# A change to a kernel

A Trainium2 kernel in raw Bass. Each change is traced through the code before it is run; then its result is given, and at the end why.

## The inputs

From the reference program:

~~~python
D_MODEL = 2048
BATCH = 1
SEQ = 256
DEPTH = 1
CHUNK = 64
PLE_DIM = 256
EPS = 1e-6
ATT_HEAD_DIM = 64
ATT_WIDTH = D_MODEL // 2
ATT_HEADS = ATT_WIDTH // ATT_HEAD_DIM
BAND_CHUNKS = 9
MAX_REL_DIST = 256
GLA_HEADS = 4
GLA_WIDTH = D_MODEL // 2
GLA_DV = GLA_WIDTH // GLA_HEADS
GLA_KEY_WIDTH = GLA_WIDTH // 2
GLA_DK = GLA_KEY_WIDTH // GLA_HEADS
GLA_GATE_RANK = 16
GLA_GATE_TAU = 16.0
MIX_WIDTH = ATT_WIDTH + GLA_WIDTH
IN_SPLITS = (ATT_WIDTH, ATT_WIDTH, ATT_WIDTH,
             GLA_KEY_WIDTH, GLA_KEY_WIDTH,
             GLA_WIDTH, GLA_WIDTH,
             GLA_GATE_RANK)
IN_PROJ_WIDTH = sum(IN_SPLITS)
D_FF = 5632
CONV_WIDTH = 3
HEAD_DIM = 64
A_Q_HEADS = 16
A_KV_HEADS = 4
A_GROUP = A_Q_HEADS // A_KV_HEADS
WINDOW = 128
B_HEADS = 16
BLOCK = 128
D_FF_2 = ((8 * D_MODEL // 3 + 255) // 256) * 256
A_Q_W = A_Q_HEADS * HEAD_DIM
A_KV_W = A_KV_HEADS * HEAD_DIM
B_W = B_HEADS * HEAD_DIM
IN_WIDTH = sum(IN_SPLITS_2)
_drawn_inputs = setup_inputs
def setup_inputs(seed=0):
    out = dict(first_inputs(seed))
    for name, value in second_inputs(seed + 1).items():
        if name != "x":
            out[name + "_2"] = value
    return out
def setup_inputs(seed=0):
    import zlib
    import numpy as np
    out = dict(_drawn_inputs(seed))
    spreads = {}
    factors = {'b_ffn_conv': 3.537,
     'norm_ple_w': 6.219,
     'norm_mix_g_2': 5.25,
     'sink_logits_2': 34.841,
     'norm_ffn_g_2': 4.071,
     'norm_final_g_2': 7.633}
    for name, (base, spread) in spreads.items():
        noise = np.random.default_rng([zlib.crc32(name.encode()), seed]).standard_normal(out[name].shape)
        drawn = base * np.exp(spread * noise) if base else spread * noise
        out[name] = __import__('jax').numpy.asarray(drawn.astype(out[name].dtype))
    for name, factor in factors.items():
        out[name] = (out[name] * factor).astype(out[name].dtype)
    return out
~~~

## The kernel

This version passes the check below. Parts that the changes do not touch are left out, as marked.

~~~python
from contextlib import ExitStack
import concourse.bass as bass
from concourse import mybir
F32 = mybir.dt.float32
F32R = mybir.dt.float32r
ACT = mybir.ActivationFunctionType
ALU = mybir.AluOpType
AXX = mybir.AxisListType.X
P = 128
T = 256
TB = T // P
D = 2048
KT = D // P
NT = 512
EPS = 1e-6
RING = 4
CHUNK_KT = 2
HD = 64
# ... lines 19 to 24 left out
GLA_DV = 256
GLA_KW = GLA_HEADS * GLA_DK
GLA_W = GLA_HEADS * GLA_DV
RANK = 16
TAU = 16.0
LOOK = 64
# ... lines 31 to 36 left out
FF = 5632
FKT = FF // P
# ... lines 39 to 54 left out
C_DOWN2 = C_UP2 + 2 * FF // NT * 8
C_END = C_DOWN2 + D // NT * FKT // 2
# ... lines 57 to 66 left out
A_DOWN2 = (A_UP2[0] + 11, A_UP2[1] + 11)
# ... lines 68 to 76 left out
N_IN1, N_F1, N_PLE, N_END1, N_IN2, N_F2, N_END2 = range(7)
QG_COL, KG_COL, VG_COL = 0, GLA_KW, 2 * GLA_KW
# ... lines 79 to 106 left out
def pair(v, p):
    return v[p] if isinstance(v, tuple) else v
def two_blocks_kernel(nc, x, p, norm_mix_w, w_in, rel_bias, w_gate_up, b_gate, gla_norm_w, w_out, norm_ffn_w,
# ... lines 110 to 112 left out
    with ctx:
        def sem(name):
            return ctx.enter_context(nc.semaphore(name))
        place = [nc.sbuf_base + (-nc.sbuf_base) % 64]
        def sb(name, shape, dt=F32, at=None):
            size = 4
            for n in shape[1:]:
                size *= n
            size += -size % 64
            if at is None:
                at = place[0]
                place[0] += size
            else:
                ends.append(at + size)
# ... lines 127 to 133 stand in the diff
        place[0] += -place[0] % 2048
        X = sb("X", [P, TB, D])
        stationary = place[0]
        AH = sb("AH", [P, KT, T], F32R)
        AL = sb("AL", [P, KT, T], F32R)
        WR = sb("WR", [P, RING, CHUNK_KT, NT])
        WH = sb("WH", [P, RING, CHUNK_KT, NT], F32R)
        WL = sb("WL", [P, RING, CHUNK_KT, NT], F32R)
        junk = sb("junk", [P, NT])
# ... lines 143 to 149 left out
        inv = sb("inv", [P, 7, TB])
        base = place[0] + (-place[0]) % 512
# ... lines 152 to 159 left out
        LA = sb("LA", [P, TB, GLA_KW], at=late_b)
# ... lines 161 to 172 left out
        QD = sb("QD", [P, GLA_HEADS, T], at=o2 + 8192)
        KI = sb("KI", [P, GLA_HEADS, T], at=o2 + 12288)
        ST = sb("ST", [P, 3, GLA_HEADS, GLA_DV], at=o2 + 16384)
        WGH = sb("WGH", [P, KT * RANK + P - RANK], F32R, at=o2 + 28672)
        WGL = sb("WGL", [P, KT * RANK + P - RANK], F32R, at=o2 + 30208)
# ... lines 178 to 193 left out
        BH = sb("BH", [P, FKT, T], F32R, at=base)
        BL = sb("BL", [P, FKT, T], F32R, at=base + FKT * T * 4)
# ... lines 196 to 203 left out
        fw2 = sb("fw2", [P, D], at=o3)
# ... lines 205 to 235 left out
        acc = ctx.enter_context(nc.psum_tensor("acc", [P, 2, TB, NT], F32))
        tp = ctx.enter_context(nc.psum_tensor("tp", [P, 4, NT], F32))
        def acc_bank(n):
            return acc[:, n // 2, n % 2, :]
        w_loaded = [sem(f"w_loaded{s}") for s in range(RING)]
        hi_done, lo_done, chunk_used = sem("hi_done"), sem("lo_done"), sem("chunk_used")
        acc_free = [sem("acc_free0"), sem("acc_free1")]
        turned, turned_hi, turned_lo = sem("turned"), sem("turned_hi"), sem("turned_lo")
        x_in = [sem(f"x_in{n}") for n in range(KT // CHUNK_KT)]
        x_scaled, squared, sums, mean, root, inv_ready = (
            sem("x_scaled"), sem("squared"), sem("sums"), sem("mean"), sem("root"), sem("inv_ready"))
        norm_first, norms_in, convs_in, masks, mask_step = sem("norm_first"), sem("norms_in"), sem("convs_in"), sem("masks"), sem("mask_step")
        bias_in, bias_masked = sem("bias_in"), sem("bias_masked")
        qk_turned, qk_copied, qk_copied_v = sem("qk_turned"), sem("qk_copied"), sem("qk_copied_v")
        s_full, s_read, s_max, s_neg, e_done, pt_full, pt_copied = (
            sem("s_full"), sem("s_read"), sem("s_max"), sem("s_neg"), sem("e_done"), sem("pt_full"),
            sem("pt_copied"))
        p_scaled = sem("p_scaled")
        rec_done = sem("rec_done")
        gate_in, gate_pad, gate_hi, gate_lo, gate_pe, gate_v = (
            sem("gate_in"), sem("gate_pad"), sem("gate_hi"), sem("gate_lo"), sem("gate_pe"), sem("gate_v"))
        gla_in, logit_full, logit_step, softplus, la_done = (
            sem("gla_in"), sem("logit_full"), sem("logit_step"), sem("softplus"), sem("la_done"))
        end_full, cum_full, end_exp, cum_exp, ke_done = (
            sem("end_full"), sem("cum_full"), sem("end_exp"), sem("cum_exp"), sem("ke_done"))
        g_turned, qk_decayed, upd_full, state_done = (
            sem("g_turned"), sem("qk_decayed"), sem("upd_full"), sem("state_done"))
        at_full, at_zero, at_copied, at_masked = sem("at_full"), sem("at_zero"), sem("at_copied"), sem("at_masked")
        og_full, og_squared, og_mean, og_root, og_inv, og_read, og_read_a, yg_done = (
            sem("og_full"), sem("og_squared"), sem("og_mean"), sem("og_root"), sem("og_inv"), sem("og_read"),
            sem("og_read_a"), sem("yg_done"))
        p_in, vec_turned, vec_ready = sem("p_in"), sem("vec_turned"), sem("vec_ready")
        u_turned, c_init, tap1, conv_done, gelu_done, h_ready, h_hi, h_lo = (
            sem("u_turned"), sem("c_init"), sem("tap1"), sem("conv_done"), sem("gelu_done"),
            sem("h_ready"), sem("h_hi"), sem("h_lo"))
        hb_turned, hb_hi, hb_lo, g_mul = sem("hb_turned"), sem("hb_hi"), sem("hb_lo"), sem("g_mul")
        fw_in, sk_in, kd_done, sink_set = sem("fw_in"), sem("sk_in"), sem("kd_done"), sem("sink_set")
        o_full, o_hi, o_lo = sem("o_full"), sem("o_hi"), sem("o_lo")
        z_full, m_done, z_read, ez_done, ln_done, sp_done, arg_full, a_done, stick_pv = (
            sem("z_full"), sem("m_done"), sem("z_read"), sem("ez_done"), sem("ln_done"), sem("sp_done"),
            sem("arg_full"), sem("a_done"), sem("stick_pv"))
        def slices_of(count):
            return lambda n: (acc_free[n % 2], pair(count, n % 2) + n // 2 + 1)
        def slices_scaled(first):
            return lambda n: (x_scaled, first + n + 1)
        masks_r = sem("masks_r")
        m_ready = sem("m_ready")
        weighted, scaled_act, scaled_dve = sem("weighted"), sem("scaled_act"), sem("scaled_dve")
# ... lines 284 to 290 stand in the diff
        def wide(v, shape):
            return v.to_broadcast(shape)
        def rows(w, kt, cols):
            return w[kt * P:(kt + CHUNK_KT) * P, cols].rearrange("(a p) n -> p a n", p=P)
        def by_row(v):
            return v.rearrange("(k p) -> k p", p=P)
        @block.sync
        def _(sp):
            def load(w, kt, cols, base, j, it=None, per=0):
                n = base + j
                first = it is None and n < RING
                at = n if it is None else n + per * it
                if not first:
                    sp.wait_ge(hi_done, at - RING + 1)
                    sp.wait_ge(lo_done, at - RING + 1)
                sp.dma_start(WR[:, n % RING], rows(w, kt, cols)).then_inc(w_loaded[n % RING], 16)
            def tile(w, col, nk, base, j0, it=None, per=0, kt0=0):
                for q in range(nk // CHUNK_KT):
                    load(w, kt0 + CHUNK_KT * q, bass.ds(col, NT), base, j0 + q, it, per)
            def plain(w, base, n0, n1):
                with sp.Fori(n0, n1) as n:
                    tile(w, n * NT, KT, base, 0, n, 8)
            sp.dma_start(norm_rows[0:KT, :], by_row(norm_mix_w)).then_inc(norm_first, 16)
            for n in range(KT // CHUNK_KT):
                cols = slice(n * T, (n + 1) * T)
                sp.dma_start(X[:, :, cols], x[:, cols].rearrange("(a p) n -> p a n", p=P)).then_inc(x_in[n], 16)
                load(w_in, CHUNK_KT * n, slice(QG1, QG1 + NT), C_IN1, n)
            def queries_and_keys(n, i):
                for q in range(KT // CHUNK_KT):
                    j = C_IN1 + 8 * n + q
                    sp.wait_ge(hi_done, j - RING + 1)
                    sp.wait_ge(lo_done, j - RING + 1)
                    for t, col in enumerate((QA1, KA1)):
                        cols = slice(col + i * (NT // 2), col + (i + 1) * (NT // 2))
                        sp.dma_start(WR[:, j % RING, :, t * (NT // 2):(t + 1) * (NT // 2)],
                                     rows(w_in, CHUNK_KT * q, cols)).then_inc(w_loaded[j % RING], 16)
# ... lines 327 to 334 left out
            with sp.Fori(0, FF // NT) as n:
                tile(w_up, n * NT, KT, C_UP1, 0, n, 16)
                tile(w_up, n * NT + FF, KT, C_UP1, 8, n, 16)
            with sp.Fori(0, D // NT // 2) as n:
                for half in range(2):
                    tile(w_down, n * (2 * NT) + half * NT, FKT, C_DOWN1, half * FKT // 2, n, FKT)
# ... lines 341 to 343 left out
            plain(w_in2, C_IN2, 0, 8704 // NT)
            with sp.Fori(0, D // NT) as n:
                tile(w_bra, n * NT, KT // 2, C_BR, 0, n, 8)
                tile(w_brb, n * NT, KT // 2, C_BR, 4, n, 8)
            plain(w_out2, C_OUT2, 0, D // NT)
            with sp.Fori(0, FF // NT) as n:
                tile(w_up2, n * NT, KT, C_UP2, 0, n, 16)
                tile(w_up2, n * NT + FF, KT, C_UP2, 8, n, 16)
# ... lines 352 to 362 stand in the diff
            pool.wait_ge(mask_step, 1)
            pool.affine_select(out=ident[:], in_=ident[:], compare_op=ALU.not_equal, fill=1.0, base=0,
                               pattern=[[-1, P]], channel_multiplier=1).then_inc(masks, 1)
            for n, w in enumerate((norm_ffn_w, norm_ple_w, norm_mix_g2, norm_ffn_g2, final_w)):
                pool.dma_start(norm_rows[(n + 1) * KT:(n + 2) * KT, :], by_row(w)).then_inc(norms_in, 16)
            pool.dma_start(norm_rows[6 * KT:, :], by_row(gla_norm_w)).then_inc(norms_in, 16)
            for tap in range(3):
                pool.dma_start(conv_rows[:, tap], by_row(w_conv[tap])).then_inc(convs_in, 16)
# ... lines 371 to 388 left out
            pool.wait_ge(chunk_used, 3)
# ... lines 390 to 392 left out
            pool.wait_ge(chunk_used, 20)
# ... lines 394 to 404 left out
            pool.wait_ge(chunk_used, C_PROJ)
# ... lines 406 to 414 left out
                               pattern=[[1, 2 * P]], channel_multiplier=-1).then_inc(kd_done, 1)
            pool.wait_ge(acc_free[0], A_IN2 + 2)
            for tb in range(TB):
                for twin in range(2):
                    pool.tensor_copy(KD[:, tb, :, twin, :], PQ[:, tb, KA2:KA2 + KV_HEADS * HD]
                                     .rearrange("p (g d) -> p g d", d=HD)).then_inc(kd_done, 1)
            pool.wait_ge(hb_lo, 2 * (FF // NT))
# ... lines 422 to 446 stand in the diff
                for g in gs:
                    n = group + g
                    if every:
                        pe.wait_ge(*ready(g))
                    elif ready is not None and g % 2 == 0:
                        pe.wait_ge(*ready(g // 2))
                    if n >= 4:
                        pe.wait_ge(turned_lo, n - 3)
                    for k in range(2):
                        for tb in range(TB):
                            mm = pe.transpose(tp[:, n % 4, k * T + tb * P:k * T + (tb + 1) * P],
                                              src(2 * g + k, tb), ident[:])
                    mm.then_inc(turned, 1)
            def x_cols(kt, tb):
                return X[:, tb, kt * P:(kt + 1) * P]
            def turn_ahead(src, group, ready, q0):
                def go(q):
                    if q0 <= q < q0 + 4:
                        turn(src, group, [q - q0], ready)
                return go
            def turned_tile(src, group, H, L, nk, base, a, count, ready=None, ahead=False, also=None):
                if not ahead:
                    turn(src, group, range(4), ready)
                def rest(q):
                    if also is not None:
                        also(q)
                    if q < 4 and nk == KT:
                        turn(src, group, [4 + q], ready)
# ... lines 475 to 484 stand in the diff
                    tile(H, L, KT, base, 8 * n, n % 2, pair(count, n % 2) + n // 2,
                         between=after if n == D // NT - 1 else None)
            def half(h):
                return slice((h % 2) * HD, (h % 2 + 1) * HD)
            def scores(p, g, Q, K, k_at):
                for a, b, c in ((0, P, P), (P, T, T)):
                    for h in (2 * p, 2 * p + 1):
                        o = tp[:, banks(p)[h % 2], a:a + c]
                        mm = pe.matmul(o, Q[half(h), p, a:b], K[half(h), k_at(h), 0:c], start=True, stop=True)
                        if a:
                            mm.then_inc(s_full, 1)
            def turn_weights(p, g, B, extra=0):
                pe.wait_ge(p_scaled, 2 * g + 2)
                for h in range(2):
                    for b in range(3):
                        col = b * P + (extra if b else 0)
                        mm = pe.transpose(tp[:, banks(p)[h], b * P:(b + 1) * P], B[:, h, col:col + P], ident[:])
                    mm.then_inc(pt_full, 1)
            def weigh(p, B, v_of):
                o = tp[:, banks(p)[0], :]
                for kb in range(TB):
                    for h in range(2):
                        mm = pe.matmul(o[half(h), kb * P:T], v_of(2 * p + h, kb), B[:, h, kb * T:kb * T + T - kb * P],
                                       start=(kb == 0), stop=(kb == 1), skip_group_check=True)
                mm.then_inc(o_full, 1)
# ... lines 510 to 512 left out
            def turn_convs(q):
# ... lines 514 to 520 left out
                for n in range(4):
                    mm = pe.transpose(acc_bank(2)[:, n * 2 * FKT:(n + 1) * 2 * FKT], conv_rows[:, n, :],
                                      ident[0:2 * FKT, 0:2 * FKT])
                mm.then_inc(vec_turned, 1)
# ... lines 525 to 532 left out
            def turn_four(m, block_of, bank):
                for b in range(4):
                    mm = pe.transpose(tp[:, bank, b * P:(b + 1) * P], block_of(b // TB, b % TB), ident[:])
                mm.then_inc(qk_turned, 1)
# ... lines 537 to 541 left out
            def gate_logits():
                pe.wait_ge(gate_lo, 1)
                for k in range(KT):
                    cols = slice(k * RANK, k * RANK + P)
                    pe.matmul(tp[:, 0, 0:T], WGH[:, cols], AH[:, k], start=(k == 0), stop=False)
                    pe.matmul(tp[:, 0, 0:T], WGH[:, cols], AL[:, k], start=False, stop=False)
                    mm = pe.matmul(tp[:, 0, 0:T], WGL[:, cols], AH[:, k], start=False, stop=(k == KT - 1))
                mm.then_inc(gate_pe, 1)
            def gla_slot(s):
                if s == GATE_SLOT:
                    gate_logits()
                elif s == UP_SLOT:
                    pe.wait_ge(gate_v, 1)
                    pe.wait_ge(gla_in, 32)
                    for tb in range(TB):
                        mm = pe.matmul(tp[:, 2 + tb, :], glT[:, tb * P:(tb + 1) * P], wgu[:], start=True, stop=True)
                    mm.then_inc(logit_full, 1)
                elif s == DECAY_SLOT:
                    pe.wait_ge(masks, 6)
                    pe.wait_ge(la_done, 1)
                    for tb in range(TB):
                        mm = pe.matmul(tp[:, tb, :], tri_gt[:], LA[:, tb, :], start=True, stop=True)
                    mm.then_inc(end_full, 1)
                elif s == DECAY_SLOT + 1:
                    for tb in range(TB):
                        for h in range(GLA_HEADS):
                            mm = pe.matmul(tp[:, 2 + h // 2, (h % 2) * T + tb * P:(h % 2) * T + (tb + 1) * P],
                                           LA[:, tb, h * P:(h + 1) * P], tri_le[:], start=True, stop=True)
                    mm.then_inc(cum_full, 1)
                elif GTURN_SLOT <= s < GTURN_SLOT + GLA_HEADS:
# ... lines 572 to 576 left out
                    for m, col in enumerate((QG_COL, KG_COL)):
                        for tb in range(TB):
                            mm = pe.transpose(tp[:, h, m * T + tb * P:m * T + (tb + 1) * P],
                                              P1[:, tb, col + h * P:col + (h + 1) * P], ident[:])
                    mm.then_inc(g_turned, 1)
                elif s in (STATE_SLOT, STATE_SLOT + 1):
# ... lines 583 to 586 left out
                    for h in range(2 * (s - STATE_SLOT), 2 * (s - STATE_SLOT) + 2):
                        for c in range(2):
                            rows_c = slice(c * LOOK, (c + 1) * LOOK)
                            mm = pe.matmul(tp[:, 2 * c + h // 2, (h % 2) * GLA_DV:(h % 2 + 1) * GLA_DV],
# ... lines 591 to 593 left out
                    mm.then_inc(upd_full, 1)
                elif s == STATE_SLOT + 3:
                    pe.wait_ge(state_done, GLA_HEADS)
                    for h in range(GLA_HEADS):
                        mm = pe.matmul(tp[:, h // 2, (h % 2) * GLA_DV:(h % 2 + 1) * GLA_DV],
# ... lines 599 to 602 left out
                elif s == ATTN_SLOT:
                    pe.wait_ge(state_done, 2 * GLA_HEADS)
                    for tb in range(TB):
                        for h in range(GLA_HEADS):
                            cols = slice(tb * P, (tb + 1) * P)
                            mm = pe.matmul(tp[:, 2 + tb, h * P:(h + 1) * P], KI[:, h, cols], QD[:, h, cols],
                                           start=True, stop=True)
                    mm.then_inc(at_full, 1)
                elif OUT_SLOT <= s < OUT_SLOT + 4:
# ... lines 612 to 615 left out
                    for h in range(2 * hs, 2 * hs + 2):
# ... lines 617 to 620 left out
                        for half_ in range(2):
# ... lines 622 to 624 left out
                            mm = pe.matmul(o[half_ * LOOK:(half_ + 1) * LOOK, :],
# ... lines 626 to 658 left out
            for n in range(1, GATE1 // NT):
                tile(AH, AL, KT, C_IN1 + 8 * n, 0, n % 2, A_IN1 + n // 2,
                     between=lambda q: in1_slot(8 * n + q))
# ... lines 662 to 664 left out
            def turn_u(a, it, first):
                def go(q):
# ... lines 667 to 671 left out
                    for fb in range(4):
                        for tb in range(TB):
                            mm = pe.transpose(tp[:, 2 * a + fb // 2, (fb % 2) * T + tb * P:(fb % 2) * T + (tb + 1) * P],
# ... lines 675 to 695 left out
            for n in range(D // NT):
                tile(BH, BL, FKT, C_DOWN1, n * FKT // 2, n % 2, A_DOWN1 + n // 2,
                     between={0: last_u, D // NT - 1: turn_p}.get(n))
# ... lines 699 to 780 left out
            for n in range(W_TILE, S_TILE):
                tile(XH, XL, KT, C_IN2, 8 * n, n % 2, A_IN2 + n // 2,
                     between=lambda q: window_slot(8 * (n - W_TILE) + q))
            for n in range(S_TILE, IN2_TILES):
                tile(XH, XL, KT, C_IN2, 8 * n, n % 2, A_IN2 + n // 2,
                     between=lambda q: stick_slot(8 * (n - S_TILE) + q))
# ... lines 787 to 798 left out
            tile(AH, AL, KT // 2, C_BR + 8 * n, 4, 1, A_BR[1] + n, kt0=KT // 2,
                 between=turn_ahead(m_cols, G_M2, slices_merged, 0))
            four_tiles(m_cols, G_M2, MH, ML, C_OUT2, A_OUT2, slices_merged, ahead=True,
                       after=turn_ahead(x_cols, G_F2, slices_of(A_OUT2), 2))
            def turn_h(it, first):
                def go(q):
# ... lines 805 to 807 left out
                    if not first:
                        pe.wait_ge(hb_lo, 2 * it)
                    for fb in range(4):
                        for tb in range(TB):
                            mm = pe.transpose(tp[:, fb // 2, (fb % 2) * T + tb * P:(fb % 2) * T + (tb + 1) * P],
                                              HB[:, tb, fb * P:(fb + 1) * P], ident[:])
                        if fb % 2:
                            mm.then_inc(hb_turned, 1)
# ... lines 816 to 818 left out
            tile(AH, AL, KT, C_UP2, 16, 0, A_UP2[0] + 1, between=turn_h(0, True))
            tile(AH, AL, KT, C_UP2, 24, 1, A_UP2[1] + 1)
            with pe.Fori(2, FF // NT) as i:
                tile(AH, AL, KT, C_UP2, 0, 0, A_UP2[0], i, 16, between=turn_h(i - 1, False))
                tile(AH, AL, KT, C_UP2, 8, 1, A_UP2[1], i, 16)
            def last_h(q):
                turn_h(FF // NT - 1, False)(q)
                if q == (FKT - 4) // CHUNK_KT - 1:
                    pe.wait_ge(hb_lo, 2 * (FF // NT))
# ... lines 828 to 834 stand in the diff
                for j in js:
                    n = base + j
                    if n >= C_END:
                        continue
                    at = n if it is None else n + per * it
                    act.wait_ge(w_loaded[n % RING], 16 * landed(n) if it is None
                                else 16 * landed(n) + 16 * (per // RING) * it)
                    if it is not None or n >= RING:
                        act.wait_ge(chunk_used, at - RING + 1)
                    act.activation(WH[:, n % RING], WR[:, n % RING], ACT.Copy).then_inc(hi_done, 1)
            def turn(H, group, gs, w=None):
                for g in gs:
                    n = group + g
                    act.wait_ge(turned, n + 1)
                    if w is None:
                        last = act.activation(H[:, 2 * g:2 * g + 2, :].rearrange("p a t -> p (a t)"), tp[:, n % 4, :],
                                              ACT.Copy)
                    else:
                        for k in range(2):
                            last = act.activation(H[:, 2 * g + k, :], tp[:, n % 4, k * T:(k + 1) * T], ACT.Copy,
                                                  scale=gain(w, 2 * g + k))
                    last.then_inc(turned_hi, 1)
# ... lines 857 to 862 stand in the diff
                        k = 8 * norm + 2 * n + tb
                        if k:
                            act.wait_ge(squared, k)
                        act.activation(junk[:], X[:, tb, n * NT:(n + 1) * NT], ACT.Square,
                                       accum_out=ss[:, tb, n:n + 1]).then_inc(squared, 1)
            def sqrt_of(norm):
                act.wait_ge(mean, norm + 1)
                act.activation(sroot[:], smean[:], ACT.Sqrt).then_inc(root, 1)
            def hi_and_turn(base, j0, H, group, gs, w=None):
                for g in gs:
                    hi(base, [j0 + g - gs[0]])
                    turn(H, group, [g], w)
            def start(base, H, group, w, ready, norm, done=0):
                for n in range(4):
                    hi_and_turn(base, 4 + n, H, group, [4 + n], w)
                    if n >= done:
                        squares(ready, norm, [n])
                if done:
                    hi(base, [8])
                sqrt_of(norm)
            def plain(base, n_it, per=16):
# ... lines 884 to 896 left out
            def exps(n, h, S, B, M, R, extra=0):
# ... lines 898 to 901 left out
                act.activation(B[:, n % 2, 0:mid], S[:, n % 2, 0:mid], ACT.Exp, bias=M[:, h, 0:1],
                               accum_out=R[:, h, 0:1])
                act.activation(B[:, n % 2, mid:3 * P + 2 * extra], S[:, n % 2, mid:3 * P + 2 * extra], ACT.Exp,
                               bias=M[:, h, 1:2], accum_out=R[:, h, 1:2]).then_inc(e_done, 1)
            def copy_weights(p, g, B):
                for h in range(2):
# ... lines 908 to 910 left out
                    act.activation(B[:, h, :], tp[:, banks(p)[h], 0:3 * P], ACT.Copy).then_inc(pt_copied, 1)
            def out_hi(H, kt, p, g):
                act.wait_ge(o_full, g + 1)
                act.activation(H[:, kt, :], tp[:, banks(p)[0], 0:T], ACT.Copy).then_inc(o_hi, 1)
            def copy_pair(Q, K, m, p, bank):
                if m % 2 == 0:
                    act.wait_ge(qk_turned, m + 1)
                    act.activation(Q[:, p, :], tp[:, bank, 0:T], ACT.Copy, scale=HD ** -0.5)
                    act.activation(K[:, p, :], tp[:, bank, T:2 * T], ACT.Copy).then_inc(qk_copied, 1)
            def gla_slot(s):
                if s == GATE_SLOT - 3:
                    act.wait_ge(masks, 6)
                    act.activation(ident_r[:], ident[:], ACT.Copy)
                    act.activation(mask_r[:], neg_mask[:], ACT.Copy).then_inc(masks_r, 1)
                elif s == GATE_SLOT - 2:
                    act.wait_ge(gate_in, 16)
                    act.wait_ge(gate_pad, 1)
                    act.activation(WGH[:, 0:KT * RANK], WG[:].rearrange("p k n -> p (k n)"), ACT.Copy).then_inc(gate_hi, 1)
# ... lines 929 to 959 left out
                elif OUT_SLOT <= s < OUT_SLOT + 4:
                    tb, hs = divmod(s - OUT_SLOT, 2)
                    act.wait_ge(og_full, s - OUT_SLOT + 1)
                    for h in range(2 * hs, 2 * hs + 2):
# ... lines 964 to 966 left out
                        act.activation(junk[:, 0:GLA_DV], tp[:, 2 * tb + hs, (h % 2) * GLA_DV:(h % 2 + 1) * GLA_DV],
                                       ACT.Square, accum_out=osq[:, tb, h:h + 1]).then_inc(og_squared, 1)
# ... lines 969 to 971 left out
                elif s in (ROOT_SLOT, ROOT_SLOT + 1):
                    hs = s - ROOT_SLOT
                    act.wait_ge(og_inv, 1)
                    for h in range(2 * hs, 2 * hs + 2):
                        last = act.activation(P1[:, 1, VG_COL + h * GLA_DV:VG_COL + (h + 1) * GLA_DV],
                                              tp[:, 2 + hs, (h % 2) * GLA_DV:(h % 2 + 1) * GLA_DV], ACT.Copy,
                                              scale=oiv[:, 1, h:h + 1])
# ... lines 979 to 1082 left out
            def copy_window(q):
                m = PAIRS + q
                if q in (0, 2):
                    act.wait_ge(qk_turned, m + 1)
                    act.activation(QT2[:, 2 * q:2 * q + 2, :].rearrange("p a t -> p (a t)"), tp[:, q, :], ACT.Copy,
                                   scale=HD ** -0.5).then_inc(qk_copied, 1)
                elif q == 4:
                    act.wait_ge(qk_turned, m + 1)
                    act.activation(KT2[:, 0:2, :].rearrange("p a t -> p (a t)"), tp[:, q - 4, :],
                                   ACT.Copy).then_inc(qk_copied, 1)
# ... lines 1093 to 1111 left out
            def gates(n):
                a = (S_TILE + n) % 2
                act.wait_ge(chunk_used, C_IN2 + 8 * (S_TILE + n + 1))
                if n == 4:
                    act.wait_ge(o_full, 2 * PAIRS)
                for tb in range(TB):
                    last = act.activation(PG[:, tb, n * NT:(n + 1) * NT], acc[:, a, tb, :], ACT.Sigmoid,
                                          scale=inv[:, N_IN2, tb:tb + 1])
# ... lines 1120 to 1153 left out
            def up2(it, split):
                split(range(8, 12))
                act.wait_ge(inv_ready, N_F2 + 1)
                act.wait_ge(chunk_used, C_UP2 + 8 + 16 * it)
                for tb in range(TB):
                    s = act.activation(SG[:, tb, :], acc[:, 0, tb, :], ACT.Silu, scale=inv[:, N_F2, tb:tb + 1])
# ... lines 1160 to 1162 left out
                for b in range(2):
                    act.wait_ge(hb_turned, 2 * it + b + 1)
                    act.activation(BH[:, bass.ds(it * 4 + 2 * b, 2), :].rearrange("p a t -> p (a t)"), tp[:, b, :],
                                   ACT.Copy).then_inc(hb_hi, 1)
                split(range(22, 24))
            with act.Fori(0, FF // NT) as i:
                up2(i, lambda js: hi(C_UP2, js, i, 16))
            act.preload_act_table_set("sqrt_and_others")
            hi(C_DOWN2, range(8, 4 + FKT // 2))
            for n in range(1, D // NT):
                hi(C_DOWN2 + n * (FKT // 2), range(4, 8))
                squares(slices_of(A_DOWN2), N_END2, [n - 1])
                hi(C_DOWN2 + n * (FKT // 2), range(8, 4 + FKT // 2))
# ... lines 1176 to 1189 stand in the diff
                for j in js:
                    n = base + j
                    if n >= C_END:
                        continue
                    at = n if it is None else n + per * it
                    dve.wait_ge(hi_done, at + 1)
                    dve.tensor_tensor(WL[:, n % RING], WR[:, n % RING], WH[:, n % RING].bitcast(F32),
                                      ALU.subtract).then_inc(lo_done, 1)
            def turn(H, L, group, gs, w=None):
                for g in gs:
                    n = group + g
                    dve.wait_ge(turned_hi, n + 1)
                    if w is None:
                        last = dve.tensor_tensor(L[:, 2 * g:2 * g + 2, :].rearrange("p a t -> p (a t)"), tp[:, n % 4, :],
                                                 H[:, 2 * g:2 * g + 2, :].bitcast(F32).rearrange("p a t -> p (a t)"),
                                                 ALU.subtract)
                    else:
                        for k in range(2):
                            last = dve.scalar_tensor_tensor(
                                L[:, 2 * g + k, :], tp[:, n % 4, k * T:(k + 1) * T], gain(w, 2 * g + k),
# ... lines 1210 to 1216 stand in the diff
                dve.wait_ge(root, n + 1)
                dve.reciprocal(inv[:, n, :], sroot[:]).then_inc(inv_ready, 1)
                dve.wait_ge(inv_ready, n + 1)
            def scaled(dst, a, base, it, n):
                dve.wait_ge(chunk_used, base + 8 * (a + 1) + 16 * it)
                for tb in range(TB):
                    last = dve.tensor_scalar(dst(tb), acc[:, a, tb, :], inv[:, n, tb:tb + 1], None, ALU.mult)
                last.then_inc(acc_free[a], 1)
            def residual(n, a, end, it=0, per=0):
                dve.wait_ge(chunk_used, end + per * it)
                for tb in range(TB):
                    xs = X[:, tb, bass.ds(n * NT, NT)]
                    last = dve.tensor_tensor(xs, acc[:, a, tb, :], xs, ALU.add)
                last.then_inc(acc_free[a], 1)
            def lo_and_turn(base, j0, H, L, group, gs, w=None):
                for g in gs:
                    lo(base, [j0 + g - gs[0]])
                    turn(H, L, group, [g], w)
            def residuals(base, per, last, first=4):
                for n in range(D // NT):
                    if n < D // NT - 1:
                        lo(base + n * per, range(4 if n else first, 4 + per))
                    else:
# ... lines 1240 to 1245 stand in the diff
            dve.tensor_copy(vec[:, 0:KT], acc_bank(3)[:, 0:KT]).then_inc(vec_ready, 1)
            for n in range(8):
                turn(AH, AL, G_X1, [n], 0)
                lo(C_IN1, [n])
            norm(N_IN1)
            lo(C_IN1, range(8, 10))
            dve.wait_ge(vec_turned, 2)
            dve.tensor_copy(gnw[:], acc_bank(3)[:, 6 * KT:6 * KT + GLA_DV // P]).then_inc(gnw_in, 1)
            dve.tensor_copy(vec[:, KT:6 * KT], acc_bank(3)[:, KT:6 * KT]).then_inc(vec_ready, 1)
            dve.tensor_copy(vec[:, 6 * KT:], acc_bank(2)[:, 0:8 * FKT]).then_inc(acc_free[1], 1)
            dve.wait_ge(vec_ready, 2)
            dve.tensor_tensor(nw[:, 3, :], nw[:, 3, :], nw[:, 5, :], ALU.mult).then_inc(vec_ready, 1)
# ... lines 1258 to 1260 left out
            def copy_pair(Q, K, m, p, bank):
                if m % 2:
                    dve.wait_ge(qk_turned, m + 1)
                    dve.tensor_scalar(Q[:, p, :], tp[:, bank, 0:T], HD ** -0.5, None, ALU.mult)
                    dve.tensor_copy(K[:, p, :], tp[:, bank, T:2 * T]).then_inc(qk_copied_v, 1)
            def normalise(n, h, B, R, C, extra=0):
# ... lines 1267 to 1271 left out
                dve.tensor_scalar(B[:, n % 2, mid:mid + T], B[:, n % 2, mid:mid + T], C[:, h, 1:2], None,
                                  ALU.mult).then_inc(p_scaled, 1)
# ... lines 1274 to 1277 left out
            def state(c, h, bank):
# ... lines 1279 to 1282 left out
                else:
                    dve.scalar_tensor_tensor(ST[:, c, h, :], ST[:, c - 1, h, :], EB[:, h, (c + 1) * LOOK - 1:(c + 1) * LOOK],
                                             upd, ALU.mult, ALU.add).then_inc(state_done, 1)
            def gla_slot(s):
# ... lines 1287 to 1293 left out
                elif s == UP_SLOT:
                    dve.wait_ge(gla_in, 32)
                    dve.wait_ge(logit_full, 1)
                    for tb in range(TB):
                        dve.scalar_tensor_tensor(LG[:, tb, :], tp[:, 2 + tb, :], inv[:, N_IN1, tb:tb + 1], bgb[:],
                                                 ALU.mult, ALU.add).then_inc(logit_step, 1)
# ... lines 1300 to 1310 left out
                elif s == DECAY_SLOT + 2:
                    dve.wait_ge(end_exp, 1)
                    dve.tensor_tensor(KE[:], KE[:], P1[:, :, KG_COL:KG_COL + GLA_KW], ALU.mult).then_inc(ke_done, 1)
                elif GTURN_SLOT <= s < GTURN_SLOT + GLA_HEADS:
# ... lines 1315 to 1317 left out
                    dve.scalar_tensor_tensor(QD[:, h, :], tp[:, h, 0:T], GLA_DK ** -0.5, EB[:, h, :], ALU.mult,
                                             ALU.mult).then_inc(qk_decayed, 1)
                    dve.tensor_tensor(KI[:, h, :], tp[:, h, T:2 * T], EN[:, h, :], ALU.mult).then_inc(qk_decayed, 1)
# ... lines 1321 to 1332 left out
                elif s == OUT_SLOT + 3:
                    dve.wait_ge(og_squared, 2 * GLA_HEADS)
                    dve.tensor_scalar(osm[:], osq[:], 1.0 / GLA_DV, EPS, ALU.mult, ALU.add).then_inc(og_mean, 1)
# ... lines 1336 to 1346 left out
            def maxima(h):
# ... lines 1348 to 1360 left out
                dve.tensor_scalar(nmax[:, h, :], rmax[:, h, :], -1.0, None, ALU.mult).then_inc(s_neg, 1)
            def yg(n):
                i = n - R_TILES[0]
                cols = slice(VG_COL + i * NT, VG_COL + (i + 1) * NT)
# ... lines 1365 to 1458 left out
            def gated(n):
                dve.wait_ge(acc_free[n % 2], A_PLE + n // 2 + 1)
                cols = slice(n * NT, (n + 1) * NT)
# ... lines 1462 to 1475 left out
            for n in range(D // NT):
                lo(C_IN2, [9 + n])
                cols = slice(n * NT, (n + 1) * NT)
# ... lines 1479 to 1497 left out
            def window_maxima(h):
# ... lines 1499 to 1512 left out
                dve.tensor_scalar(nmax2[:, h, :], rmax2[:, h, :], -1.0, None, ALU.mult).then_inc(s_neg, 1)
            def copy_window(q):
                m = PAIRS + q
                if q in (1, 3):
                    dve.wait_ge(qk_turned, m + 1)
                    dve.tensor_scalar(QT2[:, 2 * q:2 * q + 2, :].rearrange("p a t -> p (a t)"), tp[:, q, :],
                                      HD ** -0.5, None, ALU.mult).then_inc(qk_copied_v, 1)
# ... lines 1520 to 1547 left out
            def softplus_argument(h):
# ... lines 1549 to 1553 left out
                dve.scalar_tensor_tensor(SE[:, i, :], SM[:, i, :], -2.0, z, ALU.mult, ALU.add).then_inc(z_read, 1)
# ... lines 1555 to 1572 left out
            def merge(n, second, first=None):
                ga, gb = PG[:, :, bass.ds(n * NT, NT)], PG[:, :, bass.ds(n * NT + D, NT)]
                dve.wait_ge(chunk_used, 8 * n + (C_BR + 4))
                dve.tensor_tensor(ga, acc[:, 0] if first is None else first, ga, ALU.mult).then_inc(acc_free[0], 1)
                second()
                dve.wait_ge(chunk_used, 8 * n + (C_BR + 8))
                dve.tensor_tensor(gb, acc[:, 1], gb, ALU.mult).then_inc(acc_free[1], 1)
# ... lines 1580 to 1592 left out
            def up2(it, split):
                split(range(8, 20))
                dve.wait_ge(chunk_used, C_UP2 + 16 + 16 * it)
# ... lines 1596 to 1601 left out
                for b in range(2):
                    dve.wait_ge(hb_hi, 2 * it + b + 1)
                    cols = bass.ds(it * 4 + 2 * b, 2)
                    dve.tensor_tensor(BL[:, cols, :].rearrange("p a t -> p (a t)"), tp[:, b, :],
                                      BH[:, cols, :].bitcast(F32).rearrange("p a t -> p (a t)"),
                                      ALU.subtract).then_inc(hb_lo, 1)
                split(range(22, 24))
            with dve.Fori(0, FF // NT) as i:
                up2(i, lambda js: lo(C_UP2, js, i, 16))
            for n in range(D // NT):
                if n == 0:
                    lo(C_DOWN2, range(8, 4 + FKT // 2))
                else:
                    lo(C_DOWN2 + n * (FKT // 2), range(4, 12))
                    if n == 1:
                        dve.wait_ge(fg_in, 16)
                    dve.wait_ge(squared, 8 * N_END2 + 2 * n)
                    xs = X[:, :, (n - 1) * NT:n * NT]
                    dve.tensor_tensor(xs, xs, wide(fw2[:, None, (n - 1) * NT:n * NT], [P, TB, NT]),
                                      ALU.mult).then_inc(weighted, 1)
# ... lines 1622 to 1644 stand in the diff
          'w_out_2', 'norm_ffn_g_2', 'w_ffn_in_2', 'w_ffn_down_2', 'norm_final_g_2']
def kernel(**inputs):
    import numpy as _np
    import concourse.bacc as _bacc
    from concourse import mybir as _mybir
    from concourse.bass_utils import run_bass_kernel_spmd as _run
    nc = _bacc.Bacc("TRN2", target_bir_lowering=False, num_devices=1)
    arrays, args = {}, []
# ... lines 1653 to 1662 left out
~~~

## The check

Each version is built for the chip and then run in the instruction-level simulator with its race detector on. The run must end, and the outputs must be finite and agree with the reference within bounds. A version can fail by a data race, a semaphore race, a deadlock, NaN or inf, wrong values, a read of memory that it has not written, or a refusal by the build. The simulator fills memory that was never written with NaN and refuses most reads of bytes that still belong to an earlier tile. The race detector takes semaphore waits and drains, with what follows from them, as order. Queue order serves between TensorE's matmuls and transposes, except in the row-tile case below; on another engine it does not order a compute instruction's write after an earlier compute instruction's read, whatever the distance. It also counts as data races, when nothing orders them, two engines on one PSUM bank and 32-partition quadrant, reads included; two matmuls from different row tiles of one tiling mode into one bank and quadrant; and two Pool instructions in which different Q7 cores both read or both write the same 16 partitions, the cores being counted from each operand's start partition. A wait on an engine's compute instruction covers its earlier compute instructions. Most reads of SBUF or PSUM bytes last written under another tensor's name are refused, padding included.

## Change 1, to the kernel above

~~~diff
--- before.py
+++ after.py
@@ -127,7 +127,7 @@
             return nc.alloc_sbuf_tensor_at(name, shape, dt, offset=at)
         ends = []
         vec = sb("vec", [P, 6 * KT + 4 * 2 * FKT])
-        ss = sb("ss", [P, TB, 4])
+        ss = sb("ss", [P, TB, 5])
         ssum = sb("ssum", [P, TB])
         nw = vec[:, 0:6 * KT].rearrange("p (n k) -> p n k", k=KT)
         cw = vec[:, 6 * KT:].rearrange("p (n k) -> p n k", k=2 * FKT)
@@ -284,7 +284,8 @@
         inv_both, gnw_in = sem("inv_both"), sem("gnw_in")
         def evacuated(n):
             return acc_free[n % 2], A_IN1 + n // 2 + 1
-        fg_in, out_done, last_added = sem("fg_in"), sem("out_done"), sem("last_added")
+        fg_in, out_done, last_added, early_rows, sums_clear = (
+            sem("fg_in"), sem("out_done"), sem("last_added"), sem("early_rows"), sem("sums_clear"))
         block = ctx.enter_context(nc.Block())
         def gain(w, kt):
             return gnw[:, kt % 2:kt % 2 + 1] if w is gnw else nw[:, w, kt:kt + 1]
@@ -352,11 +353,12 @@
             with sp.Fori(0, D // NT // 2) as n:
                 for half in range(2):
                     tile(w_down2, n * (2 * NT) + half * NT, FKT, C_DOWN2, half * FKT // 2, n, FKT)
-            for n, ready, count in ((0, scaled_act, 1), (3, scaled_dve, 1), (1, scaled_act, 2), (2, scaled_dve, 2)):
-                sp.wait_ge(ready, count)
-                sp.dma_start(out[:, n * NT:(n + 1) * NT].rearrange("(a p) n -> p a n", p=P),
-                             X[:, :, n * NT:(n + 1) * NT]).then_inc(out_done, 16)
-            sp.wait_ge(out_done, 16 * (D // NT))
+            for n, ready, count in ((0, scaled_act, 0), (3, scaled_dve, 0), (1, scaled_act, 2), (2, scaled_dve, 2)):
+                for tb in range(TB):
+                    sp.wait_ge(ready, count + tb + 1)
+                    sp.dma_start(out[tb * P:(tb + 1) * P, n * NT:(n + 1) * NT],
+                                 X[:, tb, n * NT:(n + 1) * NT]).then_inc(out_done, 16)
+            sp.wait_ge(out_done, 16 * TB * (D // NT))
         @block.gpsimd
         def _(pool):
             pool.memset(ident[:], 0.0).then_inc(mask_step, 1)
@@ -422,25 +424,31 @@
             pool.dma_start(fw2[:], final_g2.partition_broadcast(P)).then_inc(fg_in, 16)
         @block.tensor
         def _(pe):
-            def chunk(H, L, kt, base, j, a, first, last, it=None, per=0, into=acc):
+            def chunk(H, L, kt, base, j, a, first, last, it=None, per=0, into=acc, by_rows=False):
                 n = base + j
                 pe.wait_ge(lo_done, (n if it is None else n + per * it) + 1)
-                for k in range(CHUNK_KT):
-                    for tb in range(TB):
-                        cols = slice(tb * P, (tb + 1) * P)
-                        o, s = into[:, a, tb, :] if into is acc else into[:, tb, :], n % RING
-                        begin, end = first and k == 0, last and k == CHUNK_KT - 1
-                        pe.matmul(o, H[:, kt + k, cols], WH[:, s, k], start=begin, stop=False)
-                        pe.matmul(o, H[:, kt + k, cols], WL[:, s, k], start=False, stop=False)
-                        mm = pe.matmul(o, L[:, kt + k, cols], WH[:, s, k], start=False, stop=end)
+                places = [(k, tb) for k in range(CHUNK_KT) for tb in range(TB)]
+                if by_rows:
+                    places.sort(key=lambda place: place[1])
+                for k, tb in places:
+                    cols = slice(tb * P, (tb + 1) * P)
+                    o, s = into[:, a, tb, :] if into is acc else into[:, tb, :], n % RING
+                    begin, end = first and k == 0, last and k == CHUNK_KT - 1
+                    pe.matmul(o, H[:, kt + k, cols], WH[:, s, k], start=begin, stop=False)
+                    pe.matmul(o, H[:, kt + k, cols], WL[:, s, k], start=False, stop=False)
+                    mm = pe.matmul(o, L[:, kt + k, cols], WH[:, s, k], start=False, stop=end)
+                    if by_rows and (k, tb) == (CHUNK_KT - 1, 0):
+                        mm.then_inc(early_rows, 1)
                 mm.then_inc(chunk_used, 1)
-            def tile(H, L, nk, base, j0, a, count, it=None, per=0, each=1, kt0=0, between=None, groups=None, into=acc):
+            def tile(H, L, nk, base, j0, a, count, it=None, per=0, each=1, kt0=0, between=None, groups=None, into=acc,
+                     last_by_rows=False):
                 if into is acc:
                     pe.wait_ge(acc_free[a], count if it is None else count + each * it)
                 for q in range(nk // CHUNK_KT):
                     if groups is not None:
                         pe.wait_ge(turned_lo, groups + kt0 // 2 + q + 1)
-                    chunk(H, L, kt0 + CHUNK_KT * q, base, j0 + q, a, q == 0, q == nk // CHUNK_KT - 1, it, per, into)
+                    chunk(H, L, kt0 + CHUNK_KT * q, base, j0 + q, a, q == 0, q == nk // CHUNK_KT - 1, it, per, into,
+                          last_by_rows and q == nk // CHUNK_KT - 1)
                     if between is not None:
                         between(q)
             def turn(src, group, gs, ready=None, every=False):
@@ -475,10 +483,6 @@
                     elif q < 2:
                         turn(src, group, [4 + 2 * q, 5 + 2 * q], ready)
                 tile(H, L, nk, base, 0, a, count, groups=group, between=rest)
-            def loop_tiles(H, L, base, count, i0, i1, nk):
-                with pe.Fori(i0, i1) as i:
-                    tile(H, L, nk, base, 0, 0, pair(count, 0), i, nk)
-                    tile(H, L, nk, base, nk // 2, 1, pair(count, 1), i, nk)
             def four_tiles(src, group, H, L, base, count, ready=None, ahead=False, after=None):
                 turned_tile(src, group, H, L, KT, base, 0, pair(count, 0), ready, ahead)
                 for n in range(1, D // NT):
@@ -828,7 +832,8 @@
             pe.wait_ge(hb_lo, 2 * (FF // NT) - 2)
             tile(BH, BL, FKT, C_DOWN2, 0, 0, A_DOWN2[0], between=last_h)
             tile(BH, BL, FKT, C_DOWN2, FKT // 2, 1, A_DOWN2[1])
-            loop_tiles(BH, BL, C_DOWN2, A_DOWN2, 1, 2, FKT)
+            tile(BH, BL, FKT, C_DOWN2, FKT, 0, A_DOWN2[0] + 1)
+            tile(BH, BL, FKT, C_DOWN2, 3 * FKT // 2, 1, A_DOWN2[1] + 1, last_by_rows=True)
         @block.scalar
         def _(act):
             def hi(base, js, it=None, per=0):
@@ -857,6 +862,8 @@
             def squares(ready, norm, slices=range(4)):
                 for n in slices:
                     act.wait_ge(*ready(n))
+                    if norm == 0 and n == 0:
+                        act.wait_ge(sums_clear, 1)
                     if norm and n == 0:
                         act.wait_ge(sums, norm)
                     for tb in range(TB):
@@ -1176,14 +1183,15 @@
             act.wait_ge(last_added, 1)
             act.wait_ge(squared, 8 * N_END2 + 6)
             act.activation(junk[:], X[:, 0, D - NT:], ACT.Square, accum_out=ss[:, 0, 3:4]).then_inc(squared, 1)
+            act.wait_ge(last_added, 2)
+            act.activation(WR[:, 1, 0, 0:T], X[:, 1, D - NT:D - T], ACT.Square, accum_out=ss[:, 1, 3:4]).then_inc(squared, 1)
             sqrt_of(N_END2)
             act.wait_ge(inv_ready, N_END2 + 1)
             act.wait_ge(weighted, 3)
             for n in range(2):
                 for tb in range(TB):
                     xs = X[:, tb, n * NT:(n + 1) * NT]
-                    last = act.activation(xs, xs, ACT.Copy, scale=inv[:, N_END2, tb:tb + 1])
-                last.then_inc(scaled_act, 1)
+                    act.activation(xs, xs, ACT.Copy, scale=inv[:, N_END2, tb:tb + 1]).then_inc(scaled_act, 1)
         @block.vector
         def _(dve):
             def lo(base, js, it=None, per=0):
@@ -1210,7 +1218,7 @@
                                 H[:, 2 * g + k, :].bitcast(F32), ALU.mult, ALU.subtract)
                     last.then_inc(turned_lo, 1)
             def norm(n):
-                dve.wait_ge(squared, 8 * (n + 1))
+                dve.wait_ge(squared, 8 * (n + 1) + (1 if n == N_END2 else 0))
                 dve.tensor_reduce(ssum[:], ss[:], AXX, ALU.add).then_inc(sums, 1)
                 dve.wait_ge(sums, n + 1)
                 dve.tensor_scalar(smean[:], ssum[:], 1.0 / D, EPS, ALU.mult, ALU.add).then_inc(mean, 1)
@@ -1240,6 +1248,7 @@
                         last()
                     residual(n, n % 2, base + (n + 1) * per)
             dve.memset(smean[:], 0.0).then_inc(acc_free[0], 1)
+            dve.memset(ss[:], 0.0).then_inc(sums_clear, 1)
             dve.memset(WGH[:, KT * RANK:].bitcast(F32), 0.0)
             dve.memset(WGL[:, KT * RANK:].bitcast(F32), 0.0).then_inc(gate_pad, 1)
             dve.wait_ge(vec_turned, 1)
@@ -1622,23 +1631,24 @@
                     lo(C_DOWN2 + n * (FKT // 2), range(12, 4 + FKT // 2))
                 if n < D // NT - 1:
                     residual(n, n % 2, C_DOWN2 + (n + 1) * (FKT // 2))
-            dve.wait_ge(chunk_used, C_END)
+            dve.wait_ge(early_rows, 1)
             for tb in range(TB):
+                if tb:
+                    dve.wait_ge(chunk_used, C_END)
                 xs = X[:, tb, D - NT:]
                 dve.tensor_tensor(xs, acc[:, 1, tb, :], xs, ALU.add).then_inc(last_added, 1)
             dve.wait_ge(last_added, 2)
-            xs = X[:, 1, D - NT:]
-            dve.scalar_tensor_tensor(WR[:, 0, 0, :], xs, 1.0, xs, ALU.mult, ALU.mult,
-                                     accum_out=ss[:, 1, 3:4]).then_inc(squared, 1)
+            xs = X[:, 1, D - T:]
+            dve.scalar_tensor_tensor(WR[:, 0, 0, 0:T], xs, 1.0, xs, ALU.mult, ALU.mult,
+                                     accum_out=ss[:, 1, 4:5]).then_inc(squared, 1)
             norm(N_END2)
             for tb in range(TB):
                 xs = X[:, tb, 3 * NT:]
-                last = dve.scalar_tensor_tensor(xs, xs, inv[:, N_END2, tb:tb + 1], fw2[:, 3 * NT:], ALU.mult, ALU.mult)
-            last.then_inc(scaled_dve, 1)
+                dve.scalar_tensor_tensor(xs, xs, inv[:, N_END2, tb:tb + 1], fw2[:, 3 * NT:], ALU.mult,
+                                         ALU.mult).then_inc(scaled_dve, 1)
             for tb in range(TB):
                 xs = X[:, tb, 2 * NT:3 * NT]
-                last = dve.tensor_scalar(xs, xs, inv[:, N_END2, tb:tb + 1], None, ALU.mult)
-            last.then_inc(scaled_dve, 1)
+                dve.tensor_scalar(xs, xs, inv[:, N_END2, tb:tb + 1], None, ALU.mult).then_inc(scaled_dve, 1)
 _NAMES = ['x', 'p', 'norm_mix_w', 'w_in', 'att_rel_bias', 'w_gla_gate_up', 'b_gla_gate', 'gla_norm_w', 'w_out',
           'norm_ffn_w', 'w_ffn_up', 'w_ffn_conv', 'b_ffn_conv', 'w_ffn_down', 'norm_ple_w', 'w_ple_gate',
           'w_ple_proj', 'final_norm_w', 'norm_mix_g_2', 'w_in_2', 'sink_logits_2', 'w_branch_a_2', 'w_branch_b_2',
~~~

### Trace

1. The hunks, in order.
- `ss` becomes `[P, TB, 5]`.
- Two semaphores are added, `early_rows` and `sums_clear`.
- SP: four output DMAs become eight, one per (slice, tb). The waits on `scaled_act`/`scaled_dve` become `count + tb + 1`, and the final `out_done` total becomes `16 * TB * (D // NT)`.
- PE: `chunk` takes `by_rows` and can raise `early_rows`; `tile` takes `last_by_rows`; `loop_tiles` goes; the last two down tiles are unrolled.
- ACT: the first square waits on `sums_clear`; a new square goes into `WR[:, 1, 0, 0:T]` and `ss[:, 1, 3:4]`; each scaling increments.
- DVE: `norm(N_END2)` waits for one more `squared`; `ss` is memset; the tail waits on `early_rows`; its square shrinks to `T` columns and goes to `ss[:, 1, 4:5]`; each scaling increments.

2. Size of `ss`. Before: 4*2*4 = 32 bytes, padded to 64. Now: 4*2*5 = 40 bytes, padded to 64. No later address moves. The added names raise the semaphore use by two; the printed list is below the 256 on the core, of which some are reserved.

3. The fifth column. `tensor_reduce(ssum[:], ss[:], AXX, ...)` now reads columns 0..4 in all seven norms. Is column 4 ever unwritten or stale? `dve.memset(ss[:], 0.0).then_inc(sums_clear, 1)` is near the head of the DVE stream, with no printed wait before it, so it cannot be held up. Columns 0..3 are overwritten by `accum_out` in each norm, as the unmemset `ss` of the passing version required. Column 4 stays 0 for norms 0 to 5; in norm 6 only `ss[:, 1, 4]` changes, and `ss[:, 0, 4]` adds 0. The values are right.

4. Order around that memset. ACT waits `sums_clear >= 1` at norm 0, n 0, before its first `accum_out` into `ss`, so write after write is ordered; `start` takes n upward from `done`. DVE reads its own memset after `squared >= 8`, which follows ACT's wait on `sums_clear`. The chain closes that same-engine read without relying on the queue.

5. Unrolled tiles. Old loop, i = 1: `at = C_DOWN2 + j + 44*1`, j from 0 then 22; `acc_free` waits `A_DOWN2[a] + 1`. New: j0 = `FKT` = 44 and `3 * FKT // 2` = 66, with counts `A_DOWN2[a] + 1`. Since 44 % 4 = 0, the ring slots agree. The last chunk is C_DOWN2 + 66 + 21 = C_DOWN2 + 87 = C_END - 1, so `chunk_used` still ends at C_END. The one printed call of `loop_tiles` is gone with the function; whether a left-out line calls it cannot be seen.

6. Matmul order. Without `by_rows`, `places` is (0,0),(0,1),(1,0),(1,1), the old nest. With it, the stable sort gives (0,0),(1,0),(0,1),(1,1). At q = 21 `first` is false, so no `start` clears partial sums; `stop` falls on k = 1 of each bank. `early_rows` goes on the third matmul of (1,0) and `chunk_used` on that of (1,1): two different instructions, one increment each.

7. Early read of PSUM. Does DVE share a bank with the running PE? `acc` is `[P, 2, TB, NT]`, with 512 fp32 = 2 KiB per (a, tb). DVE reads `acc[:, 1, 0]`; the six remaining matmuls write `acc[:, 1, 1]`, the next bank. The Trainium skill's PSUM page makes bank × quadrant the unit of collision, and here the banks differ. Matmuls complete in program order, so `early_rows` covers every earlier write of the tb = 0 bank. For tb = 1 the code first executes `dve.wait_ge(chunk_used, C_END)`.

8. Can that wait hang? DVE issues `lo` up to C_END - 1 in the n = 3 trip (`range(4, 12)`, then `range(12, 26)`, with n ≥ C_END skipped) before `early_rows`. ACT's `hi` calls also finish before it waits on `last_added`. PE therefore gets all its `lo_done` values; nothing circular remains.

9. The new ACT scratch. `WR[:, 1, 0, 0:T]` is 256 fp32, and `X[:, 1, D - NT:D - T]` is columns 1536..1791, also 256. Earlier accesses of WR slot 1 are a DMA write, ACT's own read in `hi`, and DVE's read in `lo`. ACT's own read is not ordered by its queue. `act.wait_ge(last_added, 2)` is met only after DVE's tb = 1 add, hence after C_END, after PE's wait on `lo_done`, after DVE's wait on `hi_done`. That chain contains all three accesses. DVE's scratch is slot 0, so the two do not overlap.

10. Could the two new squares be confused on `squared`? ACT's slices 0..2 bring it to 48 + 6 = 54. DVE's increment could falsely satisfy ACT's `squared >= 54` only if it came early, but DVE itself waits `8 * N_END2 + 2 * n` = 54 at n = 3 first. After that come 55 and 56 from ACT and one from DVE; the only later wait is 57, needing all. `junk` is written by the tb = 0 square after 54; the following one does not touch `junk`, so no wait on 55 is missing.

11. Coverage and reuse. ACT's half goes to `ss[:, 1, 3]` and DVE's columns 1792..2047 to `ss[:, 1, 4]`: disjoint bytes, whole slice. Both were last read by norm 5's reduction; ACT waited `sums >= 6` at n = 0, and DVE waited on its own `sums`. DVE overwrites X columns 1536.. only after `squared >= 57`, which covers ACT's reads and its own.

12. Output. `scaled_act` gives 1, 2 for n = 0 and 3, 4 for n = 1; `scaled_dve` gives 1, 2 for n = 3 and 3, 4 for n = 2. SP waits 1, 2 / 1, 2 / 3, 4 / 3, 4, in matching order, tb for tb. Row `tb * P + p` of `out` is what the old rearrange addressed. Eight DMAs give 128 = 16*2*4; nobody waits on an intermediate value.

13. Weighing. No race, miscount or stale read follows from the printed lines. The riskiest new access is DVE's read of `acc[:, 1, 0]` while PE still runs, closed by the increment on matmul (1,0) and the separate bank; next is ACT's write into WR slot 1, closed by `last_added >= 2`. A hidden caller of `loop_tiles` is the remaining doubt. The forecast is a pass.

Verdict before the run: it passes the check (chance of passing: 92 in 100).

### Result

The version passed the check. It also gave the right result on a Trainium2 chip.

## Why change 1 passed

A near version failed with a semaphore race:

~~~text
SemaphoreRace: Activation (I-14223) waits for semaphore $121 squared >= 55, which can be met by Activation (I-14220) (incremented it to 55) and also by DVE (I-16770) (incremented it to 56): on hardware the wait may pass after either.
~~~

From that version to this one:

~~~diff
--- before.py
+++ after.py
@@ -1185,6 +1185,5 @@
             act.activation(junk[:], X[:, 0, D - NT:], ACT.Square, accum_out=ss[:, 0, 3:4]).then_inc(squared, 1)
             act.wait_ge(last_added, 2)
-            act.wait_ge(squared, 8 * N_END2 + 7)
-            act.activation(junk[:, 0:T], X[:, 1, D - NT:D - T], ACT.Square, accum_out=ss[:, 1, 3:4]).then_inc(squared, 1)
+            act.activation(WR[:, 1, 0, 0:T], X[:, 1, D - NT:D - T], ACT.Square, accum_out=ss[:, 1, 3:4]).then_inc(squared, 1)
             sqrt_of(N_END2)
             act.wait_ge(inv_ready, N_END2 + 1)
~~~

The easiest place to break is the shared count `squared`. After `last_added` reaches 2, ACT squares 256 columns of row block 1 and DVE squares the other 256. Neither waits for the other, and both increment `squared`.

The near version kept `junk` as ACT's scratch, so it put `act.wait_ge(squared, 8 * N_END2 + 7)`, that is 55, ahead of the second write. ACT's tb = 0 square should supply the 55th increment, but DVE's can also supply it. The message names both: Activation (I-14220) and DVE (I-16770). Its rule is that a wait which different increments can meet is a semaphore race.

This version writes `WR[:, 1, 0, 0:T]`, so `junk` is not rewritten and the wait goes. ACT's earlier read of that ring slot, and DVE's, lie behind `act.wait_ge(last_added, 2)`: the second add follows `chunk_used` at `C_END`, PE's waits on `lo_done` and DVE's on `hi_done`.

The remaining waits are unambiguous. ACT's 54 cannot be met by DVE's increment, because DVE itself first waits `8 * N_END2 + 2 * n` = 54 at n = 3. The 57 in `norm` needs every increment: 48 + 6 + 2 from ACT + 1 from DVE. The two results go to `ss[:, 1, 3:4]` and `ss[:, 1, 4:5]`, which are disjoint.

The trace in hindsight. Step 10's "55 and 56 from ACT" is loose: nothing orders DVE's increment after those two, and the near version's message gives 56 to DVE. Step 10 decided it: it recounted `squared` as 54 before the tail, showed that DVE's own wait for 54 keeps its increment from counting early, and saw that a scratch other than `junk` needs no wait on 55. Step 9 supplied the other half, the order on WR slot 1. Step 7 also holds: six matmuls remain, all in `acc[:, 1, 1]`, while DVE reads `acc[:, 1, 0]`.

Step 5 left a doubt over a hidden caller of `loop_tiles`; the build and run that passed settle it. The right result on the chip is reported for this version; no chip run of the near version is reported.

To carry over. When a change splits a reduction between two engines that increment one semaphore, check every intermediate wait on it for an increment from the other engine. If a scratch buffer is moved to drop such a wait, trace the order of the new buffer's earlier readers.
